# A change to a kernel

A Trainium2 kernel in raw Bass. Each change is traced through the code before it is run; then its result is given, and at the end why.

## The inputs

From the reference program:

~~~python
D_MODEL = 1024
BATCH = 1
SEQ = 128
DEPTH = 2
DEC_BATCH = 1
DEC_SEQ = 2048
PAST_LEN = 256
GRID_W = 64
N_MIXERS = 2
N_ATTN_LAYERS = (DEPTH + 1) // 2
N_MLSTM_LAYERS = DEPTH // 2
HEAD_DIM = 64
N_HEADS = D_MODEL // HEAD_DIM
N_KV_HEADS = N_HEADS // 4
GROUP = N_HEADS // N_KV_HEADS
WINDOW = 128
QBLK = 128
KWIN = QBLK + 2 * WINDOW
ROPE_BASE = 10000.0
ATTN_Q_DIM = N_HEADS * HEAD_DIM
ATTN_KV_DIM = N_KV_HEADS * HEAD_DIM
ATTN_IN_DIM = 2 * ATTN_Q_DIM + 2 * ATTN_KV_DIM
M_HEADS = 8
M_HD = D_MODEL // M_HEADS
M_DIM = M_HEADS * M_HD
M_CHUNK = 64
M_IN_DIM = 5 * M_DIM + 4 * M_HEADS
EPS = 1e-6
kernel_name = 'hybrid_dit_swa_mlstm_step'
_drawn_inputs = setup_inputs
def setup_inputs(seed: int = 0) -> dict:
    key = jax.random.key(seed)
    ks = jax.random.split(key, 24)
    def nrm(k, shape, s):
        return s * jax.random.normal(k, shape, dtype=jnp.float32)
    D = D_MODEL
    i_bias = nrm(ks[19], (N_MLSTM_LAYERS, 2, M_HEADS), 0.1)
    f_bias = 3.0 + nrm(ks[20], (N_MLSTM_LAYERS, 2, M_HEADS), 0.5)
    b_gates = jnp.stack([i_bias[:, 0], f_bias[:, 0], i_bias[:, 1], f_bias[:, 1]], axis=1).reshape(N_MLSTM_LAYERS, 4 * M_HEADS)
    return {
        'x_prompt': nrm(ks[0], (BATCH, SEQ, D), 1.0),
        'x_sample': nrm(ks[1], (DEC_BATCH, DEC_SEQ, D), 1.0),
        'cache_k': nrm(ks[2], (DEC_BATCH, N_ATTN_LAYERS, PAST_LEN, N_KV_HEADS, HEAD_DIM), 1.0),
        'cache_v': nrm(ks[3], (DEC_BATCH, N_ATTN_LAYERS, PAST_LEN, N_KV_HEADS, HEAD_DIM), 1.0),
        'state_C': nrm(ks[4], (DEC_BATCH, N_MLSTM_LAYERS, 2, M_HEADS, M_HD, M_HD), 0.5),
        'state_n': nrm(ks[5], (DEC_BATCH, N_MLSTM_LAYERS, 2, M_HEADS, M_HD), 0.5),
        'state_m': nrm(ks[6], (DEC_BATCH, N_MLSTM_LAYERS, 2, M_HEADS), 0.5),
        'c': nrm(ks[7], (DEC_BATCH, D), 1.0),
        'c_ctx': nrm(ks[8], (D,), 1.0),
        'attn_norm_w': 1.0 + nrm(ks[9], (N_ATTN_LAYERS, D), 0.02),
        'attn_ada_w': nrm(ks[10], (N_ATTN_LAYERS, D, 3 * D), 0.5 * D ** -0.5),
        'attn_ada_b': nrm(ks[11], (N_ATTN_LAYERS, 3 * D), 0.02),
        'attn_w_in': nrm(ks[12], (N_ATTN_LAYERS, D, ATTN_IN_DIM), D ** -0.5),
        'attn_sink': nrm(ks[13], (N_ATTN_LAYERS, N_HEADS), 0.5),
        'attn_w_out': nrm(ks[14], (N_ATTN_LAYERS, ATTN_Q_DIM, D), ATTN_Q_DIM ** -0.5),
        'mlstm_norm_w': 1.0 + nrm(ks[15], (N_MLSTM_LAYERS, D), 0.02),
        'mlstm_ada_w': nrm(ks[16], (N_MLSTM_LAYERS, D, 3 * D), 0.5 * D ** -0.5),
        'mlstm_ada_b': nrm(ks[17], (N_MLSTM_LAYERS, 3 * D), 0.02),
        'mlstm_w_in': nrm(ks[18], (N_MLSTM_LAYERS, D, M_IN_DIM), D ** -0.5),
        'mlstm_b_gates': b_gates,
        'mlstm_w_out': nrm(ks[21], (N_MLSTM_LAYERS, M_DIM, D), M_DIM ** -0.5),
        'final_norm_w': 1.0 + nrm(ks[22], (D,), 0.02),
    }
def setup_inputs(seed=0):
    import zlib
    import numpy as np
    out = dict(_drawn_inputs(seed))
    spreads = {}
    factors = {'state_m': 11.548,
     'attn_norm_w': 2.898,
     'attn_sink': 64.0,
     'final_norm_w': 21.443,
     'cache_k': 8.0,
     'cache_v': 8.0,
     'state_C': 3.294,
     'state_n': 3.922}
    for name, (base, spread) in spreads.items():
        noise = np.random.default_rng([zlib.crc32(name.encode()), seed]).standard_normal(out[name].shape)
        drawn = base * np.exp(spread * noise) if base else spread * noise
        out[name] = __import__('jax').numpy.asarray(drawn.astype(out[name].dtype))
    for name, factor in factors.items():
        out[name] = (out[name] * factor).astype(out[name].dtype)
    return out
~~~

## The kernel

This version passes the check below. Parts that the changes do not touch are left out, as marked.

~~~python
import math
from contextlib import ExitStack
import concourse.bass as bass
from concourse import mybir
F32 = mybir.dt.float32
F32R = mybir.dt.float32r
BF16 = mybir.dt.bfloat16
ALU = mybir.AluOpType
ACT = mybir.ActivationFunctionType
AX = mybir.AxisListType
ds = bass.ds
P = 128
# ... lines 13 to 15 left out
NS = SAMPLE // P
CTX = NS
NT = NS + 1
T = NT * P
PAST = 256
HD = 64
# ... lines 22 to 28 left out
NG = len(GROUPS)
# ... lines 30 to 34 left out
VTILES = KCOLS // P
# ... lines 36 to 52 left out
def at(n):
    return n + 1
class Shelf:
    def __init__(self, nc, base):
        self.nc, self.at = nc, base
# ... lines 58 to 63 left out
def first_stage(E, take, s_first_lo):
    nc = E.nc
    sem = lambda n: E.semaphore(n)
# ... lines 67 to 108 left out
    def sync(sp):
        for n in range(12):
# ... lines 111 to 127 left out
            if n == 7:
                for c0, src in attn_kv_columns(E, 0):
                    sp.dma_start(raw[:, :, c0:c0 + HD], src).then_inc(s_raw, 16)
# ... lines 131 to 136 left out
    def gpsimd(pool):
        def diagonal(n):
# ... lines 139 to 142 left out
            pool.tensor_scalar(diag[n % 2][:, :], E.ident[:, :], rs[:, n:n + 1], None, ALU.mult).then_inc(s_diag, 1)
# ... lines 144 to 158 left out
    def scalar(act):
        with nc.allow_non_contiguous_dma(reason="short vectors"):
            act.dma_start(cnd[:, 0, :], E.a["c"].rearrange("a (p k) -> p (a k)", k=KT)).then_inc(s_cond, 16)
            act.dma_start(cnd[:, 1, :], E.a["c_ctx"].rearrange("(p k) -> p k", k=KT)).then_inc(s_cond, 16)
            act.dma_start(E.ident[:, :], E.a["ident"]).then_inc(s_ident, 16)
# ... lines 164 to 201 left out
    def vector(dve):
# ... lines 203 to 212 left out
        dve.tensor_reduce(sel[:, :], E.ident[:, :].rearrange("p (g r) -> p r g", g=4)[:, 0:2, :], AX.X, ALU.add).then_inc(s_sel, 1)
# ... lines 214 to 224 left out
        def gate_row(n):
# ... lines 226 to 230 left out
            cols = slice((n % 6 - 4) * 512, (n % 6 - 3) * 512)
# ... lines 232 to 296 left out
    def turn_of(pe, n):
# ... lines 298 to 304 left out
        for b in range(4):
            at0 = ((c % 2) * 4 + b) * 2
            ins = pe.matmul(modps[c // 2][:, at0:at0 + 2], rows[n % 2][:, b * P:(b + 1) * P], sel[:, :],
                            start=True, stop=True)
        ins.then_inc(s_turned, 1)
    def tensor(pe):
# ... lines 311 to 334 left out
        pe.transpose(vecps[:, 0:48], vecrows, E.ident[0:48, 0:48]).then_inc(s_vec, 1)
# ... lines 336 to 338 left out
        for t in range(2):
            for h in range(NKV):
                ins = pe.transpose(E.bank[4 + t][:, h * P:(h + 1) * P],
                                   ckr[:, t, h, :, :].rearrange("p r d -> p (r d)"), E.ident[:, :])
# ... lines 343 to 368 left out
class Projection:
    def __init__(self, E, ctx, tag, blocks_per_iter, buffers=None):
        nc = E.nc
        self.E, self.B = E, blocks_per_iter
        sb = lambda n, s, d=F32: ctx.enter_context(nc.sbuf_tensor(f"{tag}_{n}", s, d))
        sem = lambda n: E.semaphore(f"{tag}_{n}")
        self.raw, self.hi, self.lo = buffers or (
            sb("w_raw", [P, KT, P]), sb("w_hi", [P, KT, P], F32R), sb("w_lo", [P, KT, P], F32R))
# ... lines 377 to 387 left out
    def pool_hi(self, pool, n, loads):
        pool.wait_ge(self.s_raw, at(loads * 16))
        for half in range(2):
            if half == 0:
# ... lines 392 to 395 left out
            k = slice(4 * half, 4 * half + 4)
            pool.tensor_copy(self.hi[:, k, :], self.raw[:, k, :]).then_inc(self.s_hi, 1)
    def act_hi(self, act, n, loads):
        act.wait_ge(self.s_raw, at(loads * 16))
        for half in range(2):
            if half == 0:
# ... lines 402 to 404 left out
            k = slice(4 * half, 4 * half + 4)
            act.copy(self.hi[:, k, :], self.raw[:, k, :]).then_inc(self.s_hi, 1)
    def dve_lo(self, dve, n, halves=(0, 1)):
        for half in halves:
            dve.wait_ge(self.s_hi, at(n * 2 + half + 1))
            k = slice(4 * half, 4 * half + 4)
# ... lines 411 to 414 left out
    def pe_slices(self, pe, n, g, bank, k0, k1):
        E = self.E
        t0, t1 = GROUPS[g]
        tok = slice(t0 * P, t1 * P)
# ... lines 419 to 429 left out
def attn_kv_columns(E, kv):
    w_in = E.a["attn_w_in"][0].rearrange("(k p) m -> p k m", p=P)
    return [(0, w_in[:, :, ds(kv * HD + 2 * D, HD)]), (HD, w_in[:, :, ds(kv * HD + (2 * D + NKV * HD), HD)])]
def phase_attn(E):
    nc = E.nc
    SWAP = [(p + 16) % 32 for p in range(32)]
    with ExitStack() as ctx:
        sem = lambda n: E.semaphore(n)
        sb = Shelf(nc, E.attn_where)
        split = lambda name, at0, cols: nc.alloc_sbuf_tensor_at(name, [P, cols], F32R, offset=at0)
        k_lo = split("k_lo", sb.at, KREQ)
        kT = sb("kT", [P, KCOLS])
        gT = sb("gT", [P, T])
        vS = sb("vS", [P, VTILES, HD])
        q_lo = split("q_lo", sb.at, SAMPLE)
        qT = sb("qT", [P, T])
        spare = E.arena
        q_hi = split("q_hi", E.arena_at + 3 * 4 * D, SAMPLE)
        cs = [spare[:, 3 + b, :].rearrange("p (a n) -> p a n", a=2) for b in range(2)]
# ... lines 449 to 456 stand in the diff
        negm, rsum, sarg, esink, den, nsk = (stats[:, x, :, :] for x in range(6))
# ... lines 458 to 464 stand in the diff
        s_khi, s_klo, s_qhi, s_qlo = (sem(x) for x in ("keys_hi", "keys_lo", "queries_hi", "queries_lo"))
        (s_shuf, s_cos, s_rope, s_gth, s_release, s_kdup, s_vT, s_vS, s_kvo, s_kvst, s_ckl, s_cvl,
         s_const, s_sin) = (sem(x) for x in (
            "shuffled", "times_cos", "rotated", "gate_tanh", "proj_bank_free", "k_doubled",
            "v_turned", "v_stored", "kv_out_ready", "kv_out_stored", "cached_k_loaded", "cached_v_loaded",
            "sink_loaded", "times_sin"))
        (s_S, s_nk, s_nm, s_p, s_pT, s_pTA, s_pTB, s_pv, s_sarg, s_es, s_den, s_rd, s_rs, s_gr, s_og, s_ogst) = (
            sem(x) for x in ("scores", "head_sinks", "neg_max", "probs", "probs_turned", "probsT_first_ready",
# ... lines 473 to 478 stand in the diff
        E.og_tile = lambda t, j: t[:, :, (NT - 1 - j) * P:(NT - j) * P]
        early_raw = [E.og_tile(E.h_full, n)[:, 0:KT - 1, :] for n in range(2)]
        early_hi, early_lo = ([E.og_tile(t, n) for n in range(2)] for t in (E.h_hi, E.h_lo))
        s_ogl, s_ohi, s_ewhi, s_eogl, s_ewlo = (sem(x) for x in (
            "early_og_loaded", "early_og_hi", "early_w_hi", "early_og_lo", "early_w_lo"))
        E.w_order = (1, 2, 0, 3, 4, 5, 6, 7)
# ... lines 485 to 488 left out
        NB = 5 * NG
# ... lines 490 to 492 left out
        def width(b):
            return P if b == CTX else 4 * P if b in (0, NS - 1) else 5 * P
        def value_tiles(b):
# ... lines 496 to 501 stand in the diff
            return pair[:, first:first + width(w // 2)]
        def window(b):
            if b == 0:
                return bass.AP(tensor=E.wmask[:, :].tensor, offset=0, ap=[[MASK, P], [3 * P, 2], [1, 2 * P]])
            return E.wmask[:, 0:width(b)]
        def keys_part(i):
            if i == NG:
                return slice(0, PAST)
            t0, wl, wc = lat_ctx(i)
            return slice(KLAT + t0, KLAT + t0 + wl)
        queries_part = lambda i: slice(i * 512, i * 512 + 512)
        QPARTS = SAMPLE // 512
        weighted, spread = E.bank[6][:, 0:P], E.bank[6][:, P:2 * P]
# ... lines 515 to 524 left out
        E.count_from_one = count_from_one
        S = first_stage(E, Shelf(nc, E.attn_where), J.s_lo)
        with nc.Block() as block:
            @block.sync
            def _(sp):
# ... lines 530 to 535 left out
                def rotary(kv, m, g):
                    rope = NG * (0, 1, 0, 2)[m] + g
                    t0, wl, wc = lat_ctx(g)
                    b, rows = rope % 2, HD if m == 0 else P
# ... lines 540 to 543 left out
                def recip_rows(kv, sub):
                    i = kv * 2 + sub
                    sp.wait_ge(s_rope, at(kv * ROPES + NG * (2 + sub)))
                    for r in range(QUADS):
# ... lines 548 to 552 left out
                        for hh in range(2):
                            sp.dma_start(shuf[HD * hh:HD * hh + HD, :], E.recip_dram[i, r, hh:hh + 1, :].partition_broadcast(HD)).then_inc(s_rb, 16)
# ... lines 555 to 562 left out
                for kv in range(NKV):
# ... lines 564 to 570 left out
                    with nc.allow_non_contiguous_dma(reason="rows of one head"):
                        sp.dma_start(kT[:, 0:PAST], E.ckt_dram[:, kv * PAST:(kv + 1) * PAST]).then_inc(s_ckl, 16)
                        sp.wait_ge(s_pv, at(kv * (2 * NT)))
                        sp.dma_start(vS[:, 0:2, :], E.cache_v[:, :, kv * HD:(kv + 1) * HD]).then_inc(s_cvl, 16)
# ... lines 575 to 580 left out
                    with nc.allow_non_contiguous_dma(reason="rows of one head"):
                        sp.dma_start(E.new_k[:, kv * HD:(kv + 1) * HD], kvout[:, 0, :]).then_inc(s_kvst, 16)
                        sp.dma_start(E.new_v[:, kv * HD:(kv + 1) * HD], kvout[:, 1, :]).then_inc(s_kvst, 16)
# ... lines 584 to 591 left out
                    if last:
# ... lines 593 to 603 left out
                        sp.wait_ge(s_pT, at(NKV * (2 * NU)))
# ... lines 605 to 613 left out
                sp.wait_ge(s_kvst, at(32 * NKV))
                sp.wait_ge(s_wo, at(48))
            @block.gpsimd
            def _(pool):
                S.gpsimd(pool)
                pool.sem_inc(J.s_hi, 2)
                def head(kv, last):
                    rope = 0
                    for m, kind in enumerate(kinds):
                        if kind == "g":
                            sub = m // 2 - 1
                            bbase = kv * (2 * NT) + sub * NT
                            def sink_less_max(b):
                                pool.wait_ge(s_nm, at(kv * (2 * NU) + sub * NU + 2 * b + 2))
                                pool.wait_ge(s_es, at(bbase + (b - 1 if b >= 2 else 0)))
# ... lines 629 to 631 left out
                            def scale(r):
# ... lines 633 to 635 left out
                                pool.wait_ge(s_og, at(bbase + 4 * r + 4))
# ... lines 637 to 642 left out
                            for b in range(NT):
# ... lines 644 to 647 left out
                                if b >= LONE:
                                    pool.wait_ge(s_rd, at(bbase + b + 1))
                                    pool.wait_ge(s_pv, at(bbase + b))
                                    settle(E, pool)
                                    pool.tensor_copy(rspr[:, :, :], rden[:, b // 4 % 4, :, b % 4].unsqueeze(2).to_broadcast([P, 2, HD])).then_inc(s_rs, 1)
# ... lines 653 to 662 left out
                        rows, dst, off = (HD, kT, KLAT) if kind == "kv" else (P, qT, 0)
# ... lines 664 to 678 left out
            def _(act):
                S.scalar(act)
                act.wait_ge(s_ready, 1)
                for kv in range(NKV):
                    for g in range(NG):
# ... lines 684 to 687 left out
                        if wc:
                            act.wait_ge(s_release, at(kv * (5 * NG) + NG))
                        ins = act.copy(kT[HD:P, KLAT + t0:KLAT + t0 + wl], kT[0:HD, KLAT + t0:KLAT + t0 + wl])
                        if wc:
                            act.copy(kT[HD:P, KREQ:KREQ + P], kT[0:HD, KREQ:KREQ + P]).then_inc(s_kdup, 1)
# ... lines 693 to 697 left out
                        act.copy(k_hi[:, keys_part(g)], kT[:, keys_part(g)]).then_inc(s_khi, 1)
                    act.wait_ge(s_pv, at(kv * (2 * NT)))
                    for r, (a, z) in enumerate(VGROUPS):
                        act.wait_ge(s_vT, at(kv * 4 + r + 1))
                        n_lat = min(z, NS) - a
                        src = E.bank[4 + r][:, 0:(z - a) * HD].rearrange("p (t d) -> p t d", d=HD)
                        if n_lat:
                            ins = act.copy(vS[:, VT_LAT + a:VT_LAT + a + n_lat, :], src[:, 0:n_lat, :])
                        if z > NS:
                            ins = act.copy(vS[:, VT_REQ:VT_REQ + 1, :], src[:, CTX - a:CTX - a + 1, :])
                        ins.then_inc(s_vS, 1)
                    act.wait_ge(s_kvst, at(kv * 32))
                    act.wait_ge(s_vT, at(kv * 4 + 4))
                    act.copy(kvout[:, 0, :], E.bank[7][:, 0:HD]).then_inc(s_kvo, 1)
                    act.copy(kvout[:, 1, :], E.bank[6][:, 0:HD]).then_inc(s_kvo, 1)
                    act.wait_ge(s_ckl, at(kv * 16 + 16))
                    act.copy(k_hi[:, keys_part(NG)], kT[:, keys_part(NG)]).then_inc(s_khi, 1)
                    for sub in range(2):
                        J.act_hi(act, kv * 5 + 2 + 2 * sub, kv * 6 + 4 + 2 * sub)
                        base = kv * (2 * NU) + sub * NU
                        bbase = kv * (2 * NT) + sub * NT
# ... lines 719 to 736 stand in the diff
                            act.wait_ge(s_den, at(bbase + (b - 1 if b >= 2 else 0)))
                            x = prob[w % 4][:, 0:width(b)]
                            act.activation(x, x, ACT.Exp, bias=negm[:, b % 2, hh:hh + 1], scale=-1.0,
                                           accum_out=rsum[:, b % 2, hh:hh + 1]).then_inc(s_p, 1)
                        act.wait_ge(s_rope, at(kv * ROPES + NG * (2 + sub)))
                        for i in range(QPARTS):
                            act.copy(q_hi[:, queries_part(i)], qT[:, queries_part(i)]).then_inc(s_qhi, 1)
                        act.wait_ge(s_pv, at(bbase))
                        for g in range(NG):
                            w = (GROUPS[g][1] - GROUPS[g][0]) * P
                            u = NG * (2 + 2 * sub) + g
                            act.wait_ge(J.s_unit, at(kv * NB + u + 1))
                            act.wait_ge(s_release, at(kv * NB + u - 1))
                            act.activation(gth[g % 2][:, 0:w], unit_bank(2, g)[:, 0:w], ACT.Tanh, scale=0.5).then_inc(s_gth, 1)
# ... lines 751 to 755 left out
                        for s in range(1, NT + 1):
                            if last and s == CTX:
                                act.wait_ge(s_wo, at(16))
                                act.wait_ge(s_S, at(NKV * (2 * NU) - 2))
# ... lines 760 to 766 stand in the diff
                        if last:
                            act.wait_ge(s_S, at(NKV * (2 * NU)))
                            act.wait_ge(s_nm, at(NKV * (2 * NU)))
                            for k in E.w_order[1:3]:
                                act.copy(E.w_hi[:, k, :], spare[:, k, :]).then_inc(s_ewhi, 1)
            @block.vector
            def _(dve):
# ... lines 774 to 777 left out
                def rope_unit(kv, rope, m, rows, dst, off, req, g):
# ... lines 779 to 781 left out
                    dve.wait_ge(J.s_unit, at(kv * NB + NG * m + g + 1))
# ... lines 783 to 794 left out
                def head(kv, last):
# ... lines 796 to 798 left out
                    for m, kind in enumerate(kinds):
                        sub = m // 2 - 1
                        base = kv * (2 * NU) + sub * NU
                        bbase = kv * (2 * NT) + sub * NT
                        def softmax_max(w):
                            b, hh = w // 2, w % 2
                            n = width(b)
                            dve.wait_ge(s_S, at(base + w + 1))
                            dve.wait_ge(s_pT, at(base + (w - 3 if w >= 4 else 0)))
                            dve.wait_ge(s_p, at(base + (2 * b - 2 if b >= 2 else 0)))
                            dve.wait_ge(s_sarg, at(bbase + (b - 1 if b >= 2 else 0)))
                            settle(E, dve)
                            x, y = prob[w % 4][:, 0:n], scores_of(w)
                            if b == 0:
                                x, y = (t.rearrange("p (a n) -> p a n", a=2) for t in (x, y))
                            dve.tensor_tensor_reduce(x, y, window(b),
# ... lines 815 to 828 stand in the diff
                            dve.wait_ge(s_es, at(bbase + b + 1))
                            dve.tensor_tensor(den[:, p, :], rsum[:, p, :], esink[:, p, :], ALU.add).then_inc(s_den, 1)
                            dve.wait_ge(s_den, at(bbase + b + 1))
                            if b == 0:
# ... lines 833 to 837 left out
                        def gate(b):
                            g = gT[:, b * P:(b + 1) * P]
                            dve.wait_ge(s_pv, at(bbase + b + 1))
# ... lines 841 to 844 left out
                            if b < LONE:
                                dve.scalar_tensor_tensor(g, weighted, 0.5, g, ALU.mult, ALU.mult).then_inc(s_og, 1)
# ... lines 847 to 849 left out
                            dve.tensor_tensor(g, weighted, g, ALU.mult).then_inc(s_og, 1)
# ... lines 851 to 858 left out
                        for g in range(NG):
                            t0, t1 = GROUPS[g]
                            w = (t1 - t0) * P
                            tok = slice(t0 * P, t1 * P)
                            if g == NG - 1 and kind != "g":
                                J.dve_lo(dve, kv * 5 + m + 1)
                            if kind == "kv":
                                if g == 0:
                                    dve.wait_ge(s_S, at(kv * (2 * NU)))
                                rope_unit(kv, rope, m, HD, kT, KLAT, KREQ, g)
                                if g == 0:
                                    dve.wait_ge(s_ogst, at(kv * 32))
                                dve.tensor_copy(gT[HD:P, tok], unit_bank(m, g)[HD:P, 0:w]).then_inc(s_release, 1)
# ... lines 872 to 875 left out
                            elif kind == "q":
# ... lines 877 to 879 left out
                                if lat_ctx(g)[2]:
                                    ins.then_inc(s_release, 1)
                                else:
                                    dve.wait_ge(s_cos, at(kv * ROPES + rope + 1))
                                    dve.sem_inc(s_release, 1)
# ... lines 885 to 887 left out
                            else:
# ... lines 889 to 902 left out
                                dve.scalar_tensor_tensor(gT[:, tok], gth[g % 2][:, 0:w], 1.0, unit_bank(m, g)[:, 0:w],
                                                         ALU.add, ALU.mult).then_inc(s_release, 1)
                        if kind != "g":
                            continue
                        for s in range(1, NT + 2):
                            if 2 <= s < NT:
# ... lines 909 to 915 stand in the diff
                            if s in (6, 8) and not (last and m == 4):
                                J.dve_lo(dve, kv * 5 + m + 1, (s // 2 - 3,))
                            if s in (11, NT - 1) and last and m == 4:
                                n = s // CTX
# ... lines 920 to 922 left out
                            if s >= NT and last and m == 4:
                                k, c = E.w_order[0], slice((s - NT) * 512, (s - NT) * 512 + 512)
# ... lines 925 to 934 left out
            def _(pe):
                def unit(kv, m, g, k0=0, k1=KT):
                    sub = m // 2 - 1
                    if k0 > 0:
                        pass
                    elif kinds[m] == "g":
# ... lines 941 to 947 stand in the diff
                        elif g == 3:
                            pe.wait_ge(s_release, at(kv * NB + NG * m + 1))
                        elif g == 4 and sub == 1:
                            pe.wait_ge(s_og, at(kv * (2 * NT) + NT))
                    elif m != 1 and g < 4:
                        pe.wait_ge(s_nm, at(kv * (2 * NU) + (NU if m == 3 else 0) - (2 if g < 2 and (kv or m) else 0)))
                    else:
                        pe.wait_ge(s_release, at(kv * NB + NG * m + g - 3))
                    J.pe_slices(pe, kv * 5 + m, g, unit_bank(m, g), k0, k1)
                def values_turned(kv):
                    if kv == 0:
                        pe.wait_ge(S.s_ha, NT)
# ... lines 960 to 966 stand in the diff
                        for t in range(a, z):
                            ins = pe.transpose(E.bank[4 + r][:, (t - a) * HD:(t - a + 1) * HD],
                                               gT[HD:P, t * P:(t + 1) * P], E.ident[HD:P, HD:P])
                        ins.then_inc(s_vT, 1)
                def keys_turned(kv):
                    pe.wait_ge(s_kdup, at(kv * NG + NG))
                    pe.transpose(E.bank[7][:, 0:P], kT[:, KREQ:KREQ + P], E.ident[:, :]).then_inc(s_vT, 1)
                def attend(kv, sub, after):
                    m = 2 + 2 * sub
                    base = kv * (2 * NU) + sub * NU
                    bbase = kv * (2 * NT) + sub * NT
                    def scores(b):
                        if b >= 1:
                            pe.wait_ge(s_nm, at(base + 2 * b))
                        rows = [slice(HD * hh, HD * hh + HD) for hh in range(2)]
                        q = [qT[r, b * P:(b + 1) * P] for r in rows]
                        if b == CTX:
                            for hh, r in enumerate(rows):
                                pe.matmul(E.bank[2 * hh + 1][:, 0:P], q[hh], kT[r, KREQ:KREQ + P],
# ... lines 986 to 988 left out
                        t = slice(b * P, (b + 1) * P)
                        parts = ((q_lo, k_hi), (q_hi, k_lo), (q_hi, k_hi))
                        for n, (x, y) in enumerate(parts):
                            for hh, r in enumerate(rows):
                                pe.matmul(E.bank[2 * hh][:, 256:512], x[r, t], y[r, 0:PAST], start=(n == 0), stop=(n == 2))
                        for n, (x, y) in enumerate(parts):
                            for hh, r in enumerate(rows):
                                ins = pe.matmul(E.bank[2 * hh + 1][:, 0:k1 - k0], x[r, t], y[r, k0:k1],
                                                start=(n == 0), stop=(n == 2))
# ... lines 998 to 1012 stand in the diff
                            pe.wait_ge(s_rd, at(bbase + b + 1))
                            pe.transpose(E.bank[6][0:8, P:2 * P], rden[:, b // 4, :, :].rearrange("p h b -> p (h b)"), E.ident[:, :]).then_inc(s_rq, 1)
# ... lines 1015 to 1026 stand in the diff
                        unit(kv, m, g)
                    pe.wait_ge(s_qlo, at((kv * 2 + sub) * QPARTS + QPARTS))
                    pe.wait_ge(s_release, at(kv * NB + NG * m))
                    if sub == 0:
# ... lines 1031 to 1036 left out
                    pe.wait_ge(s_release, at(kv * NB + NG * m + 4))
                    turn(0)
                    for s in range(2, NT + 2):
# ... lines 1040 to 1057 left out
                        if s == 2:
                            pe.wait_ge(s_release, at(kv * NB + NG * m + 5))
# ... lines 1060 to 1062 left out
                def first_tiles(k, og, w, start=False):
                    for n in range(2):
                        for half in range(2):
                            pe.matmul(E.bank[2 * n + half][:, :], og[n][:, k, :], w[:, k, half * 512:half * 512 + 512],
# ... lines 1067 to 1093 left out
                first, second = E.w_order[0:2]
                pe.wait_ge(s_ewhi, at(2))
                first_tiles(second, early_hi, E.w_hi)
                first_tiles(second, early_lo, E.w_hi)
                pe.wait_ge(s_ewlo, at(2))
                first_tiles(first, early_hi, E.w_low)
                pe.wait_ge(s_ewlo, at(3))
                first_tiles(second, early_hi, E.w_low)
def first_output(E, L, take):
    nc = E.nc
    sem = lambda n: E.semaphore(f"{n}_out0")
# ... lines 1105 to 1132 left out
    ybank = [E.PS[:, 0:2, :], E.PS[:, 2:4, :]]
# ... lines 1134 to 1162 left out
    def gpsimd(pool):
# ... lines 1164 to 1170 left out
        def high(n):
# ... lines 1172 to 1175 left out
        for n in range(NT):
# ... lines 1177 to 1182 left out
            if n >= 1:
                high(n - 1)
# ... lines 1185 to 1188 left out
        high(NT - 1)
        pool.wait_ge(s_y, NT)
    def scalar(act):
# ... lines 1192 to 1205 left out
        for k in range(EARLY_W, KT):
            act.copy(w_hi[:, k, :], raw[:, k, :]).then_inc(s_whi, 1)
# ... lines 1208 to 1225 left out
    def vector(dve):
# ... lines 1227 to 1236 left out
        def low(n):
# ... lines 1238 to 1254 left out
        for n in range(NT):
# ... lines 1256 to 1261 left out
            if n >= 2:
                modulate(n - 1)
                low(n - 1)
# ... lines 1265 to 1270 left out
            if n == 1:
                modulate(0)
                low(0)
        modulate(NT - 1)
        low(NT - 1)
        dve.wait_ge(s_y, NT)
    def tensor(pe):
        def product(n, half, k):
# ... lines 1279 to 1350 left out
class GateTiles:
    def __init__(self, E, nat, shelf):
        self.E = E
        tile = lambda name, shape: shelf(f"gt_{name}", shape)
        sem = lambda n: E.semaphore(f"gt_{n}")
# ... lines 1356 to 1376 left out
    def act_abs(self, act, s_chunks):
        pair = lambda t: t[:, :].rearrange("p (d t) -> p d t", d=2)
        forget = lambda t: t[:, :, :].rearrange("p (d x) t -> p d x t", x=2)[:, :, 1, :]
        act.wait_ge(s_chunks, 32)
        act.activation(pair(self.lf), forget(self.G), ACT.Abs).then_inc(self.s_mag, 1)
        act.activation(pair(self.lfc), forget(self.Gc), ACT.Abs).then_inc(self.s_mag, 1)
# ... lines 1383 to 1411 left out
    def dve(self, dve, s_consts, s_m0, J):
        E = self.E
# ... lines 1414 to 1419 left out
        pair = lambda t: t[:, :].rearrange("p (d t) -> p d t", d=2)
# ... lines 1421 to 1432 left out
        for rows, G, lf, b, U, R in sets:
            dve.tensor_tensor(pair(U), part(G, 0), pair(b), ALU.subtract).then_inc(self.s_U, 1)
# ... lines 1435 to 1443 left out
        dve.tensor_tensor(pair(self.EMc), pair(self.bc), pair_of(self.MWc), ALU.add).then_inc(self.s_cem, 1)
# ... lines 1445 to 1471 left out
        dve.tensor_tensor(pair(self.EM), pair(self.b), self.MW[:, 0:2, :], ALU.add).then_inc(self.s_em, 1)
# ... lines 1473 to 1487 left out
    def pe_rows(self, pe):
        E = self.E
        pe.wait_ge(self.s_rev, 1)
        pe.wait_ge(self.s_R, 2)
        for x, t in enumerate((self.R, self.b)):
            for d, order in ((0, E.ident[:, :]), (1, self.rev[:, :])):
                at0 = x * 2 * P + d * P
# ... lines 1495 to 1501 left out
        E = self.E
# ... lines 1503 to 1515 left out
        E = self.E
# ... lines 1517 to 1526 left out
class FinalOutput:
    def __init__(self, E):
        self.E = E
        sem = lambda n: E.semaphore(f"{n}_out1")
# ... lines 1531 to 1534 left out
        slot = lambda h, k: h[:, k, 1024:2048]
# ... lines 1536 to 1545 left out
        self.s_w = [sem(f"w_loaded{half}") for half in range(2)]
# ... lines 1547 to 1557 left out
        with self.E.nc.allow_non_contiguous_dma(reason="512-byte rows"):
            sp.dma_start(self.og_raw[n % 3][:, k0:k1, :], self.E.ogT_dram[k0:k1, :, n * P:(n + 1) * P].rearrange("k p t -> p k t")).then_inc(self.s_og[n % 3], 16)
    def sp_weights(self, sp):
        w_out = self.E.a["mlstm_w_out"][0].rearrange("(k p) m -> p k m", p=P)
        for half in range(2):
            sp.dma_start(self.w_raw[half], w_out[:, :, half * 512:half * 512 + 512]).then_inc(self.s_w[half], 16)
    def sp_early(self, sp):
        E = self.E
# ... lines 1566 to 1594 left out
    def act_first_og(self, act, i, gT):
        hi, raw = self.og_hi[0], self.og_raw[0]
        if i < 2:
            act.wait_ge(self.s_og[0], 16)
            k = slice(0, 4) if i == 0 else slice(4, KT - 1)
            act.copy(hi[:, k, :], raw[:, k, :]).then_inc(self.s_first_hi, 1)
        else:
            act.copy(hi[:, KT - 1, :], gT[:, 0:P]).then_inc(self.s_first_hi, 1)
# ... lines 1603 to 1607 left out
    def act(self, act):
        E = self.E
        for half in range(2):
            act.wait_ge(self.s_w[half], 16)
        for k in range(KT):
            for half in range(2):
                act.copy(self.w_hi[half][:, k, :], self.w_raw[half][:, k, :]).then_inc(self.s_whi, 1)
# ... lines 1615 to 1626 left out
    def dve(self, dve):
        E = self.E
# ... lines 1629 to 1633 left out
        for k in range(KT):
            for half in range(2):
                dve.wait_ge(self.s_whi, 2 * k + half + 1)
# ... lines 1637 to 1660 left out
    def pe(self, pe):
        E = self.E
# ... lines 1663 to 1665 left out
        for i in range(KT + LAG):
            for half in range(2):
                if i < KT:
                    pe.wait_ge(self.s_whi, 2 * i + half + 1)
# ... lines 1670 to 1673 left out
            for half in range(2):
                if k >= 0:
                    pe.wait_ge(self.s_wlo, 2 * k + half + 1)
# ... lines 1677 to 1692 left out
def phase_mlstm(E):
    nc = E.nc
    NB = 5
    E1 = MHD + 1
    with ExitStack() as ctx:
        fixed = Shelf(nc, E.where)
        sb = lambda n, s, d=F32: fixed(f"m_{n}", s, d)
        sem = lambda n: E.semaphore(f"m_{n}")
        E.causal = sb("causal", [P, 2, P])
        E.cols = sb("gate_columns", [P, MH, NT, 3, 2])
        E.decay = sb("decay_factors", [P, 2, MH, NS])
# ... lines 1704 to 1708 left out
        gth = sb("gth", [P, 512])
# ... lines 1710 to 1727 left out
        s_bc = [sem(f"rows_loaded{x}") for x in range(NB)]
# ... lines 1729 to 1735 left out
        NU = 5 * NG
# ... lines 1737 to 1749 left out
        E.count_from_one = count_from_one
# ... lines 1751 to 1754 left out
        EARLY = 12
        with nc.Block() as block:
            @block.sync
            def _(sp):
# ... lines 1759 to 1788 left out
                def head(h, last):
                    sp.wait_ge(s_num, at(h * NT))
                    settle(E, sp)
                    with nc.allow_non_contiguous_dma(reason="normaliser columns"):
                        for d, slot in ((0, 0), (1, NS)):
                            sp.dma_start(CC[:, d, slot, 0:MHD], E.a["state_C"][0, 0, d, ds(h, 1)].rearrange("a d e -> d (a e)")).then_inc(s_st, 16)
                            sp.dma_start(CC[:, d, slot, MHD:E1], E.a["state_n"][0, 0, d, ds(h, 1)].rearrange("a d -> d a")).then_inc(s_st, 16)
# ... lines 1796 to 1803 left out
                    for c in range(NT):
# ... lines 1805 to 1815 left out
                        sp.wait_ge(s_num, at(h * NT + max(c - NB + 1, 0)))
# ... lines 1817 to 1821 left out
                    first = EARLY * P if last else 0
                    if last:
                        sp.wait_ge(s_og, at(h * NT + EARLY))
                        sp.dma_start(E.ogT_dram[h, :, 0:first], gT[:, 0:first]).then_inc(s_oga, 16)
# ... lines 1826 to 1830 left out
                    sp.dma_start(E.ogT_dram[ds(h, 1), :, first:T].rearrange("a p t -> (a p) t"), gT[:, first:T]).then_inc(s_ogst, 16)
# ... lines 1832 to 1838 left out
            def _(pool):
# ... lines 1840 to 1850 left out
                def head(h, last):
                    def rows(c):
                        x = c % NB
                        per = -((x - NT) // NB)
                        pool.wait_ge(s_bc[x], at(h * (16 * per) + 16 * (c // NB + 1)))
# ... lines 1856 to 1876 left out
            def _(act):
                def value_columns(h, g, bank, done):
# ... lines 1879 to 1882 left out
                    act.copy(vt[g % 2][:, 0:w], bank[:, 0:w]).then_inc(s_vev, 1)
                def value_tiles(h, g, bank):
                    t0, t1 = GROUPS[g]
                    act.wait_ge(s_vT, at(h * NG + g + 1))
                    act.copy(v1[:, t0:t1, 0:MHD], bank[:, 0:(t1 - t0) * P].rearrange("p (c e) -> p c e", e=P)).then_inc(s_v1, 1)
# ... lines 1888 to 1904 left out
                def head(h, last):
                    def evac(u):
# ... lines 1907 to 1912 left out
                        elif kinds[m] == "q":
                            act.copy(qT[:, tok], src).then_inc(s_relA, 1)
                        elif kinds[m] == "o":
                            act.activation(gT[:, tok], src, ACT.Tanh, scale=0.5).then_inc(s_relA, 1)
                        else:
                            act.wait_ge(s_relD, at(h * NG + g))
                            act.activation(gth[:, 0:w], src, ACT.Tanh, scale=0.5).then_inc(s_gth, 1)
# ... lines 1920 to 1932 left out
                    for i in range(NA):
# ... lines 1934 to 1941 left out
                        for c in (2 * i - 2, 2 * i - 1):
                            if 0 <= c < NT:
# ... lines 1944 to 1950 left out
                                act.copy(dst, E.bank[6 + c % 2][:, 0:2 * E1].rearrange("p (d e) -> p d e", d=2)).then_inc(s_kvb, 1)
# ... lines 1952 to 1978 left out
            def _(dve):
                O.vector(dve)
                dve.tensor_copy(L.rev[:, :], bass.AP(tensor=E.ident[:, :].tensor, offset=NS - 1, ap=[[P, P], [NS, MH], [-1, NS]])).then_inc(L.s_rev, 1)
# ... lines 1982 to 2061 left out
            def _(pe):
# ... lines 2063 to 2081 left out
                def head(h, last):
# ... lines 2083 to 2094 left out
                    def key_turn(s):
# ... lines 2096 to 2099 left out
                        pe.transpose(E.bank[4 + s % 2][:, 0:P], kT[:, s * P:(s + 1) * P], E.ident[:, :]).then_inc(s_kT, 1)
# ... lines 2101 to 2143 left out
                    for s in range(STEPS):
# ... lines 2145 to 2176 left out
                        if c >= 0:
# ... lines 2178 to 2180 left out
                            pe.transpose(turned, hm[c % 3][:, :], E.ident[:, :]).then_inc(s_hT, 1)
# ... lines 2182 to 2186 left out
def build(nc, a, outs):
    E = Env()
    E.nc, E.a = nc, a
    (E.out_prompt, E.out_sample, new_k, new_v, E.new_C, E.new_n, E.new_m) = outs
    E.out_prompt = E.out_prompt[0]
    E.out_sample = E.out_sample[0]
    E.new_k = new_k[0, 0].rearrange("s h d -> s (h d)")
    E.new_v = new_v[0, 0].rearrange("s h d -> s (h d)")
    E.cache_v = a["cache_v"][0, 0].rearrange("(t p) h d -> p t (h d)", p=P)
    E.x_tile = lambda n: a["x_sample"][0, ds(n * P, P), :] if not isinstance(n, int) else a["x_sample"][0, n * P:(n + 1) * P, :]
    dram = lambda n, s: nc.dram_tensor(n, s, F32, kind="Internal").ap()
    E.gates_dram = dram("gate_rows", [2, 2, D])
    E.ckt_dram = dram("cached_keys_turned", [P, NKV * PAST])
    E.recip_dram = dram("reciprocals_by_token", [2 * NKV, 3, 2, 4 * P])
    E.ogT_dram = dram("gated_output", [KT, P, T])
    E.x1_dram = dram("layer0_output", [T, D])
    E.gate_dram = dram("gates_by_token", [4 * MH, SAMPLE])
    E.gate_ctx_dram = dram("gates_by_token_ctx", [4 * MH, P])
    E.rows_lat = dram("gate_rows_mlstm", [MH * NS, 4, P])
    E.rows_ctx = dram("gate_rows_mlstm_ctx", [MH, 4, P])
    with ExitStack() as ctx:
        sb = lambda n, s, d=F32: ctx.enter_context(nc.sbuf_tensor(n, s, d))
        E.s_tick = ctx.enter_context(nc.semaphore("tick"))
        E.s_kept = ctx.enter_context(nc.semaphore("last_attention_output_stored"))
# ... lines 2211 to 2214 left out
        E.semaphore = semaphore
        E.from_one = lambda: list(phase_semaphores)
# ... lines 2217 to 2220 left out
        E.start_at_one = start_at_one
# ... lines 2222 to 2227 left out
        E.PS = ctx.enter_context(nc.psum_tensor("psum", [P, 8, 512], F32))
        E.bank = [E.PS[:, b, :] for b in range(8)]
        E.ident = sb("ident", [P, P])
        E.eps = sb("eps", [P, 1])
        E.one = sb("one", [P, 1])
        E.hscale = sb("hscale", [P, 2, 2, KT])
        E.hshift = sb("hshift", [P, 2, 2, KT])
# ... lines 2235 to 2273 left out
    row, col = (t // 64).astype(f), (t % 64).astype(f)
# ... lines 2275 to 2291 left out
~~~

## The check

Each version is built for the chip and then run in the instruction-level simulator with its race detector on. The run must end, and the outputs must be finite and agree with the reference within bounds. A version can fail by a data race, a semaphore race, a deadlock, NaN or inf, wrong values, a read of memory that it has not written, or a refusal by the build. The simulator fills memory that was never written with NaN and refuses most reads of bytes that still belong to an earlier tile.

## Change 1, to the kernel above

~~~diff
--- before.py
+++ after.py
@@ -449,8 +449,8 @@
         shuf = spare[:, 5, 0:512]
         flat = spare[:, :, :].rearrange("p a n -> p (a n)")
         prob = [flat[:, 5 * D + 512 + b * 640:5 * D + 512 + (b + 1) * 640] for b in range(4)]
-        probT = [sb(f"probT{b}", [P, 2, 5, P]) for b in range(2)]
-        gth = [probT[1][:, :, :, :].rearrange("p h t q -> p (h t q)")[:, e * 512:(e + 1) * 512] for e in range(2)]
+        probT = [sb(f"probT{b}", [P, 10, P]) for b in range(2)]
+        gth = [probT[1][:, :, :].rearrange("p t q -> p (t q)")[:, e * 512:(e + 1) * 512] for e in range(2)]
         k_hi = sb("k_hi", [P, KREQ], F32R)
         sink = sb("sink", [P, NHEAD])
         stats = sb("stats", [P, 6, 2, 2])
@@ -458,7 +458,7 @@
         rden = sb("rden", [P, 4, 2, 4])
         rspr = sb("rspr", [P, 2, HD])
         rturned = sb("rturned", [8, P])
-        kvout = probT[0][:, 0, 0, :].rearrange("p (a d) -> p a d", a=2)
+        kvout = probT[0][:, 0, :].rearrange("p (a d) -> p a d", a=2)
         J = Projection(E, ctx, "attn", 5, E.first_w)
         s_cs = [sem(f"rotary_loaded{b}") for b in range(2)]
         s_wo = sem("w_out_loaded")
@@ -473,6 +473,7 @@
                              "probsT_second_ready", "pv_done", "sink_minus_max", "sink_exp", "denominator", "recip_den", "recip_spread",
                              "gate_over_den", "o_gated", "o_stored"))
         w_in = E.a["attn_w_in"][0].rearrange("(k p) m -> p k m", p=P)
+        s_upper = sem("upper_halves_of_last_tiles")
         s_rq, s_rt, s_rw, s_rb, s_scaled = (sem(x) for x in (
             "recip_turned", "recip_copied", "recip_stored", "recip_rows_loaded", "o_scaled"))
         NU = 2 * NT
@@ -496,6 +497,15 @@
             if b == CTX:
                 return [VT_REQ]
             return [0, 1] + [VT_LAT + b + x for x in (-1, 0, 1) if 0 <= b + x < NS]
+        PAIRED = 8
+        LONG = NS - 2
+        def long_before(b):
+            return min(max(b - 1, 0), LONG)
+        def turned_half(slot, half):
+            if slot < PAIRED:
+                return E.bank[4 + half][:, slot * HD:(slot + 1) * HD]
+            at0 = (slot - PAIRED) * P + half * HD
+            return E.bank[7][:, at0:at0 + HD]
         def scores_of(w):
             pair = E.PS[:, 2 * (w % 2):2 * (w % 2) + 2, :].rearrange("p a n -> p (a n)")
             first = 256 if w // 2 < CTX else 512
@@ -719,18 +729,16 @@
                         def sink_exp(b):
                             act.wait_ge(s_sarg, at(bbase + b + 1))
                             act.activation(esink[:, b % 2, :], sarg[:, b % 2, :], ACT.Exp).then_inc(s_es, 1)
-                        def turned_second(b):
+                        def turned_pairs(b):
                             act.wait_ge(s_pT, at(base + 2 * b + 2))
                             if b == 0 and sub == 0:
                                 act.wait_ge(s_kvst, at(kv * 32 + 32))
+                            if b == 1:
+                                act.wait_ge(s_release, at(kv * NB + NG * (3 + 2 * sub)))
                             act.wait_ge(s_pv, at(bbase + (b - 1 if b >= 2 else 0)))
-                            n = min(4, len(value_tiles(b)))
-                            ins = act.copy(probT[b % 2][:, 1, 0:n, :],
-                                           E.bank[5][:, 0:n * P].rearrange("p (t q) -> p t q", t=n))
-                            if len(value_tiles(b)) == 5:
-                                ins = act.copy(probT[b % 2][:, :, 4, :],
-                                               E.bank[7][:, 0:2 * P].rearrange("p (h q) -> p h q", h=2))
-                            ins.then_inc(s_pTB, 1)
+                            n = min(PAIRED, 2 * len(value_tiles(b)))
+                            act.copy(probT[b % 2][:, 0:n, :].rearrange("p t (a q) -> p t a q", a=2),
+                                     E.PS[:, 4:6, 0:n * HD].rearrange("p a (t q) -> p t a q", q=HD)).then_inc(s_pTB, 1)
                         def exponential(b, hh):
                             w = 2 * b + hh
                             act.wait_ge(s_nm, at(base + w + 1))
@@ -760,7 +768,7 @@
                                 act.copy(E.w_hi[:, 1, :], spare[:, 1, :]).then_inc(s_ewhi, 1)
                             if 2 <= s < NT:
                                 exponential(s, 0)
-                            turned_second(s - 1)
+                            turned_pairs(s - 1)
                             if 2 <= s < NT:
                                 exponential(s, 1)
                                 sink_exp(s)
@@ -815,14 +823,13 @@
                                                      scale=-(HD ** -0.5), scalar=nsk[:, sub, hh:hh + 1],
                                                      op0=ALU.add, op1=ALU.min,
                                                      accum_out=negm[:, b % 2, hh:hh + 1]).then_inc(s_nm, 1)
-                        def turned_first(b):
-                            dve.wait_ge(s_pT, at(base + 2 * b + 1))
+                        def turned_rest(b):
+                            if len(value_tiles(b)) < 5:
+                                return
+                            dve.wait_ge(s_pT, at(base + 2 * b + 2))
                             dve.wait_ge(s_pv, at(bbase + (b - 1 if b >= 2 else 0)))
-                            if b == 0 and sub == 0:
-                                dve.wait_ge(s_kvst, at(kv * 32 + 32))
-                            n = min(4, len(value_tiles(b)))
-                            dve.tensor_copy(probT[b % 2][:, 0, 0:n, :],
-                                            E.bank[4][:, 0:n * P].rearrange("p (t q) -> p t q", t=n)).then_inc(s_pTA, 1)
+                            dve.tensor_copy(probT[b % 2][:, PAIRED:10, :],
+                                            E.bank[7][:, 0:2 * P].rearrange("p (t q) -> p t q", t=2)).then_inc(s_pTA, 1)
                         def denominators(b):
                             p = b % 2
                             dve.wait_ge(s_p, at(base + 2 * b + 2))
@@ -909,7 +916,7 @@
                                 softmax_max(2 * s)
                                 softmax_max(2 * s + 1)
                             if s < NT + 1:
-                                turned_first(s - 1)
+                                turned_rest(s - 1)
                                 denominators(s - 1)
                             if s >= 2:
                                 gate(s - 2)
@@ -941,7 +948,7 @@
                         if g == 0 and sub == 0:
                             pe.wait_ge(s_vS, at(kv * 3 + 3))
                         elif g == 0:
-                            pe.wait_ge(s_pTA, at(kv * (2 * NT) + NT))
+                            pe.wait_ge(s_pTA, at(kv * (2 * LONG) + LONG))
                             pe.wait_ge(s_pTB, at(kv * (2 * NT) + NT))
                         elif g == 2 and sub == 0:
                             pe.wait_ge(s_kvo, at(kv * 2 + 2))
@@ -960,7 +967,7 @@
                         pe.wait_ge(S.s_hd, NT)
                     pe.wait_ge(s_release, at(kv * NB + NG))
                     pe.wait_ge(s_og, at(kv * (2 * NT)))
-                    pe.wait_ge(s_pTA, at(kv * (2 * NT)))
+                    pe.wait_ge(s_pTA, at(kv * (2 * LONG)))
                     pe.wait_ge(s_pTB, at(kv * (2 * NT)))
                     settle(E, pe)
                     for r, (a, z) in enumerate(VGROUPS):
@@ -998,15 +1005,22 @@
                                 if n == 2:
                                     ins.then_inc(s_S, 1)
                     def turn(b):
-                        pe.wait_ge(s_pTA, at(bbase + b))
+                        pe.wait_ge(s_pTA, at((kv * 2 + sub) * LONG + long_before(b)))
                         pe.wait_ge(s_pTB, at(bbase + b))
-                        for hh in range(2):
-                            w = 2 * b + hh
-                            pe.wait_ge(s_p, at(base + w + 1))
-                            for t in range(len(value_tiles(b))):
-                                out = E.bank[4 + hh][:, t * P:(t + 1) * P] if t < 4 else E.bank[7][:, hh * P:(hh + 1) * P]
-                                ins = pe.transpose(out, prob[w % 4][:, t * P:(t + 1) * P], E.ident[:, :])
-                            ins.then_inc(s_pT, 1)
+                        n = len(value_tiles(b))
+                        tiles = [(hh, t) for hh in range(2) for t in range(n)]
+                        low, high = tiles, tiles[PAIRED:] + tiles[:PAIRED]
+                        pe.wait_ge(s_p, at(base + 2 * b + 2))
+                        for i, pair in enumerate(zip(low, high)):
+                            if i == PAIRED:
+                                pe.wait_ge(s_upper, at((kv * 2 + sub) * LONG + long_before(b + 1)))
+                            for half, (hh, t) in enumerate(pair):
+                                r = slice(half * HD, half * HD + HD)
+                                ins = pe.transpose(turned_half(hh * n + t, half), prob[(2 * b + hh) % 4][r, t * P:(t + 1) * P],
+                                                   E.ident[r, r])
+                            if n == 5 and i == 1:
+                                ins.then_inc(s_upper, 1)
+                        ins.then_inc(s_pT, 2)
                     def pv(b):
                         pe.wait_ge(s_og, at(bbase + b))
                         if b < LONE and b % 4 == 3:
@@ -1015,12 +1029,12 @@
                         if b >= LONE:
                             pe.wait_ge(s_rs, at((kv * 2 + sub) * (NT - LONE) + b - LONE + 1))
                             pe.transpose(spread, rspr[:, :, :].rearrange("p h d -> p (h d)"), E.ident[:, :])
-                        pe.wait_ge(s_pTA, at(bbase + b + 1))
+                        pe.wait_ge(s_pTA, at((kv * 2 + sub) * LONG + long_before(b + 1)))
                         pe.wait_ge(s_pTB, at(bbase + b + 1))
                         tiles = value_tiles(b)
                         for t, v in enumerate(tiles):
                             for hh in range(2):
-                                ins = pe.matmul(weighted[HD * hh:HD * hh + HD, :], vS[:, v, :], probT[b % 2][:, hh, t, :],
+                                ins = pe.matmul(weighted[HD * hh:HD * hh + HD, :], vS[:, v, :], probT[b % 2][:, hh * len(tiles) + t, :],
                                                 start=(t == 0), stop=(t == len(tiles) - 1))
                         ins.then_inc(s_pv, 1)
                     for g in range(3):
~~~

### Trace

1. Hunks in order.
 - `probT` becomes `[P, 10, P]`, and `gth` and `kvout` are re-viewed.
 - `s_upper` is added, with `PAIRED`, `LONG`, `long_before` and `turned_half` (banks 4, 5, 7).
 - ACT: `turned_pairs` replaces `turned_second`, with one copy from banks 4 and 5 and a new `s_release` wait.
 - DVE: `turned_rest` replaces `turned_first`, reading bank 7 for five-tile blocks only. Its `s_kvst` wait goes.
 - PE: `s_pTA` counts change in `unit`, `values_turned`, `turn` and `pv`. `turn` transposes half-tiles and adds 2 to `s_pT` once. `pv` indexes `hh * len(tiles) + t`.

2. Shapes and aliases. `[P,2,5,P]` and `[P,10,P]` both hold 1280 columns, so space is unchanged. `gth[0]` is columns 0:512 and `gth[1]` is 512:1024, which are slots 0 to 7 of `probT[1]`. `kvout` is slot 0 of `probT[0]`, 128 columns. No view moved.

3. Block counts. DEC_SEQ 2048 gives NS = 16, CTX = 16, NT = 17, LONG = 14. `value_tiles` gives 4 for b=0, 5 for b=1..14, 4 for b=15 and 1 for b=16. `long_before` gives 0, 0, 1, ..., 13 for b=14, 14 for b=15 and 14 for b=16. That is exactly the number of five-tile blocks before b, and `long_before(b + 1)` includes b.

4. Does every half-tile land in its place? For n=5, `tiles` has ten entries and `high` starts with (1,3), (1,4), then (0,0).
 - i=0: half 0 slot 0 to bank 4 columns 0:64; half 1 slot 8 to bank 7 columns 64:128.
 - i=1: half 0 slot 1 to bank 4; half 1 slot 9 to bank 7 columns 192:256.
 - i=2: slot 2 to bank 4; half 1 slot 0 to bank 5.
 - i=8: half 0 slot 8 to bank 7 columns 0:64; half 1 slot 6 to bank 5.
 - i=9: half 0 slot 9 to bank 7 columns 128:192; half 1 slot 7 to bank 5.
 All ten slots have both halves. With n=4 there are eight pairs and `high` equals `tiles`; with n=1 there are two. Bank 7 is untouched in both cases. Input `[64,128]` against a 64 by 64 identity on the same partitions gives `[128,64]`, matching the destination.

5. Row-tile collision. Rows 0:64 and 64:128 are different row tiles, and the Trainium skill's PSUM page says two TensorE writes from different row tiles into one bank need synchronisation. Banks 4 and 5 each see one row tile during a turn. Bank 7 sees row tile 64 at i=0,1 and row tile 0 at i=8,9. The inc at `i == 1` sits on slot 9's upper half, and slot 8's was issued before it; the TensorE page says matmuls complete in program order. The wait at `i == PAIRED` asks for `(kv*2+sub)*14 + long_before(b+1)`: at kv=0, sub=0, b=1 that is 1, the increment just issued; b=14 asks 14; sub=1, b=1 asks 15. It cannot pass early, and the increment precedes it on PE, so it cannot hang. Closed.

6. `ins.then_inc(s_pT, 2)`. The total per block stays 2. Could an odd threshold suffer? `softmax_max(4)` asks base+1, now met at base+2 by `turn(0)`, which is merely later. `turned_pairs` and `turned_rest` ask 2b+2. The end waits ask for whole totals. The skill's overview says compute semaphores go by 1; whether the builder refuses a matmul increment of 2 is not shown, and the quantity is a plain count argument. This stays a small residual risk. Completion order makes the last transpose cover both row tiles.

7. `turn` now waits `s_p` at base+2b+2 before any transpose. Can that cycle? On ACT at step s the order is `exponential(s,0)`, `turned_pairs(s-1)`, `exponential(s,1)`. `turned_pairs(s-1)` needs `turn(s-1)`, which needs `exponential(s-1,1)`, issued one step before. On DVE, `softmax_max(2s)` needs `turn(s-2)`. `turned_rest(s-1)` needs `turn(s-1)`, whose exponentials wait at most for `denominators(s-3)`. No cycle. The PE order in lines 1040 to 1057 is left out.

8. Operand of the ACT copy. The source `E.PS[:, 4:6, 0:n*HD]` is viewed p t a q with steps 64, 512, 1; the destination has steps 128, 64, 1. For n=8 the source spans two full banks. The errata page says TRN2 allows one instruction to read several PSUM banks. The destination is SBUF. n is 8, 8, 8, 2 for blocks 0, 1..14, 15, 16, and each read column was written by that turn. The DVE copy covers bank 7 columns 0:256 into slots 8 and 9.

9. Who protects banks 4, 5, 7 from the next turn? `turn(b)` waits `s_pTB` at bbase+b and `s_pTA` at `long_before(b)`. For b=2 that is 2 ACT copies and 1 DVE copy, all earlier ones. For b=16 it is 16 and 14. ACT reads 4 and 5 while DVE reads 7, so no bank is shared.

10. `gth` against the new ACT write. ACT now writes all of slots 0 to 7 of `probT[1]` at b=1, where DVE formerly wrote part in its own order behind its `gth` reads. The new wait `kv*NB + NG*(3+2*sub)` equals NG*(m+1) with m=2+2*sub, that is, every gate unit released, and each release is attached to the DVE instruction reading `gth`. Later odd blocks inherit it. DVE emits those releases before its s loop, so no cycle. The next sub's tanh waits `s_pv` at bbase.

11. `kvout`. ACT writes slot 0 at b=0 behind `s_kvst` at kv*32+32. DVE writes only slots 8, 9, so its removed wait protected nothing it now writes.

12. `probT` reuse and read. Both copies wait `s_pv` at b-1, so `pv(b-2)` has finished. `pv(b)` waits for b+1 ACT copies and `long_before(b+1)` DVE copies, then reads `hh*n+t`: for b=1 slots 0..9, for b=15 slots 0..7, for b=16 slots 0 and 1. These agree with the writers.

13. Ordering lost with fewer `s_pTA` increments. `unit` at g=0, sub=1 asks kv*28+14 and `s_pTB` at kv*34+17: all of sub 0's copies, and DVE reads nothing in banks 4, 5 for those blocks. Bank 6 is guarded by `s_og`: g=4 asks it for 17, and `pv` asks it for bbase+b. `values_turned` asks kv*28, kv*34 and `s_og` kv*34. Every printed `s_pTA` wait uses the new count.

14. Weighing. The riskiest access is the lower-half write to bank 7 at i=8, closed by the `s_upper` wait; next is ACT over `gth`, closed by the `s_release` wait. Slot maps, counts and aliases agree throughout. What remains is the increment of 2 and any left-out users of `s_pTA`. The forecast is that it passes.

Verdict before the run: it passes the check (chance of passing: 83 in 100).

### Result

The version passed the check. It also gave the right result on a Trainium2 chip.

## Why change 1 passed

A near version failed with a data race:

~~~text
PsumBankConflict: PSUM bank conflict (core 0): PE WRITE(psum) and the earlier PE WRITE(psum) both use PSUM bank 7, partitions 0-31, and nothing orders them: the earlier instruction is PE instruction #719 and engine PE is only synchronized with PE instructions through #695. PSUM collision: two Tensor Engine matmuls from different row tiles (stationary operands at SBUF partitions 64 and 0, tiling mode 64x128) write the same PSUM bank quadrant (partitions 0-127 and 0-127) without ordering. The PE array runs different row tiles of one tiling mode concurrently; on trn2 this is NRT error 1004 (PSUM_COLLISION) at 4 or more fp32 columns per matmul and silently wrong sums at 1-2 columns.
[cut]
~~~

From that version to this one:

~~~diff
--- before.py
+++ after.py
@@ -474,4 +474,5 @@
                              "gate_over_den", "o_gated", "o_stored"))
         w_in = E.a["attn_w_in"][0].rearrange("(k p) m -> p k m", p=P)
+        s_upper = sem("upper_halves_of_last_tiles")
         s_rq, s_rt, s_rw, s_rb, s_scaled = (sem(x) for x in (
             "recip_turned", "recip_copied", "recip_stored", "recip_rows_loaded", "o_scaled"))
@@ -1008,17 +1009,16 @@
                         pe.wait_ge(s_pTB, at(bbase + b))
                         n = len(value_tiles(b))
-                        first = [(0, t) for t in range(n)]
-                        second = [(1, t) for t in range(n)]
-                        low = first + second
-                        high = first[0:4] + second[3:5] + first[4:5] + second[0:3] if n == 5 else low
-                        waited = 0
-                        for pair in zip(low, high):
+                        tiles = [(hh, t) for hh in range(2) for t in range(n)]
+                        low, high = tiles, tiles[PAIRED:] + tiles[:PAIRED]
+                        pe.wait_ge(s_p, at(base + 2 * b + 2))
+                        for i, pair in enumerate(zip(low, high)):
+                            if i == PAIRED:
+                                pe.wait_ge(s_upper, at((kv * 2 + sub) * LONG + long_before(b + 1)))
                             for half, (hh, t) in enumerate(pair):
-                                if hh >= waited:
-                                    pe.wait_ge(s_p, at(base + 2 * b + hh + 1))
-                                    waited = hh + 1
                                 r = slice(half * HD, half * HD + HD)
                                 ins = pe.transpose(turned_half(hh * n + t, half), prob[(2 * b + hh) % 4][r, t * P:(t + 1) * P],
                                                    E.ident[r, r])
+                            if n == 5 and i == 1:
+                                ins.then_inc(s_upper, 1)
                         ins.then_inc(s_pT, 2)
                     def pv(b):
~~~

The weak point is bank 7. `turned_half` sends both halves of slots 8 and 9 there. In a five-tile block, rows 64 to 127 write it at i=0 and i=1, and rows 0 to 63 write it at i=8 and i=9. The rule comes from the message and from the Trainium skill's PSUM page: different row tiles may not write one bank at the same time, and software must order them.

What keeps it right is `ins.then_inc(s_upper, 1)` on slot 9's upper half, with `pe.wait_ge(s_upper, ...)` at `i == PAIRED`. The value asked equals the number of five-tile blocks up to and including b: 1 at b=1, 14 at b=14, 15 at b=1 of sub 1. Only this turn's own increment can meet it.

The near version had neither line. Its `high` list put slots 8 and 9 at pairs 4 and 5 (`second[3:5]`), while the lower halves still came at 8 and 9. Its `s_p` waits come before this turn's upper-half writes to bank 7 and so do not order PE behind them. The message names stationary operands at partitions 64 and 0 in bank 7, with PE synchronized only through #695 and the earlier write being #719. The pair is likely an upper half of slot 8 or 9 and the lower half of slot 8. From one turn to the next, the `s_pTA` wait orders bank 7 through the DVE copy.

The trace in hindsight. The forecast was right. Step 5 decided it: it placed bank 7's two row tiles at pairs 0, 1 and 8, 9 and closed them with `s_upper`, the lines missing from the near version.

Step 7 is false in "wait at most for `denominators(s-3)`". `exponential(s-1,1)` also waits `act.wait_ge(s_nm, at(base + w + 1))`, which is `softmax_max(2s-1)`, issued on DVE in step s-1, later than `denominators(s-3)` in step s-2. It precedes `turned_rest(s-1)` on DVE, so the conclusion of no cycle stands.

Step 7 also rested on the left-out PE loop. The result settles that doubt, and step 6's open question of `ins.then_inc(s_pT, 2)`: it built and ran. No left-out user of `s_pTA` caused a failure.

To carry over. When a full transpose is split into two 64-row halves, list per PSUM bank which row tile writes it and in what order. Where both halves reach one bank, look between them on PE for a semaphore wait whose value only this round's increment can meet, or for an explicit drain.
